# A change to a kernel

A Trainium2 kernel in raw Bass. Each change is traced through the code before it is run; then its result is given, and at the end why.

## The inputs

From the reference program:

~~~python
D_MODEL = 1024
BATCH = 1
SEQ = 512
DEPTH = 1
GRID_W = 64
CTX_LEN = 256
NA_HEADS = 8
NA_HEAD_DIM = 64
NA_WIN_ROWS = 8
NA_WIN_COLS = 16
GLA_HEADS = 4
GLA_DK = 64
GLA_DV = 128
GLA_GATE_RANK = 16
GLA_GATE_TAU = 16.0
GLA_LOG_ALPHA_MIN = -1.0
GLA_CHUNK = 64
ROPE_THETA = 10000.0
D_FF = ((8 * D_MODEL + 3 * 256 - 1) // (3 * 256)) * 256
N_MOD = 6
NORM_EPS = 1e-6
NEG_INF = -1e30
NA_WIDTH = NA_HEADS * NA_HEAD_DIM
GLA_QK_WIDTH = GLA_HEADS * GLA_DK
GLA_V_WIDTH = GLA_HEADS * GLA_DV
IN_SPLITS = (NA_WIDTH, NA_WIDTH, NA_WIDTH, GLA_QK_WIDTH, GLA_QK_WIDTH, GLA_V_WIDTH, GLA_V_WIDTH,
             2 * GLA_GATE_RANK, D_MODEL, D_MODEL)
IN_OFFSETS = tuple(int(o) for o in np.cumsum(IN_SPLITS)[:-1])
D_IN = sum(IN_SPLITS)
DEPTH_2 = 2
MLA_HEADS = 8
MLA_NOPE = 64
MLA_ROPE = 32
MLA_V = 64
MLA_Q_RANK = 256
MLA_KV_RANK = 128
Q_BLOCK = 128
CONV_CH = 512
CONV_WIDTH = 31
RET_HEADS = 4
RET_DK = 128
RET_DV = 256
RET_CHUNK = 128
N_BRANCH = 3
ROPE_BASE = 10000.0
def setup_inputs(seed=0):
    out = dict(first_inputs(seed))
    for name, value in second_inputs(seed + 1).items():
        if name != "x":
            out[name + "_2"] = value
    return out
def setup_inputs(seed=0):
    import zlib
    import numpy as np
    out = dict(_drawn_inputs(seed))
    spreads = {}
    factors = {'na_q_norm_g': 8.0,
     'na_k_norm_g': 8.0,
     'na_rpb': 5.838,
     'gla_norm_g': 4.972,
     'ln_ffn_post_2': 3.261,
     'mla_q_norm_2': 8.0,
     'mla_kv_norm_2': 8.0,
     'conv_ln_g_2': 11.345,
     'conv_ln_b_2': 11.568,
     'ret_gn_g_2': 13.002}
    for name, (base, spread) in spreads.items():
        noise = np.random.default_rng([zlib.crc32(name.encode()), seed]).standard_normal(out[name].shape)
        drawn = base * np.exp(spread * noise) if base else spread * noise
        out[name] = __import__('jax').numpy.asarray(drawn.astype(out[name].dtype))
    for name, factor in factors.items():
        out[name] = (out[name] * factor).astype(out[name].dtype)
    return out
~~~

## The kernel

This version passes the check below. Parts that the changes do not touch are left out, as marked.

~~~python
from contextlib import ExitStack
import numpy as np
import concourse.bass as bass
from concourse import mybir
F32 = mybir.dt.float32
F32R = mybir.dt.float32r
I32 = mybir.dt.int32
ACT = mybir.ActivationFunctionType
ALU = mybir.AluOpType
AX = mybir.AxisListType.X
T = 512
TC = 256
# ... lines 13 to 44 left out
    def up(self, *names):
        self.n += 1
        for name in names:
            self.at[name] = (self.sem, self.n)
        return self.sem, 1
# ... lines 50 to 54 left out
    def wait_ge(self, sem, value):
        if sem is not None and self.seen.get(id(sem), 0) < value:
            self.seen[id(sem)] = value
            self.e.wait_ge(sem, value)
class Dry:
    def then_inc(self, sem, n):
        return self
    def wait_ge(self, sem, n):
        return self
    def matmul(self, *a, **k):
        return self
    def transpose(self, *a, **k):
        return self
    def activation(self, *a, **k):
        return self
    def tensor_tensor(self, *a, **k):
        return self
    def tensor_scalar(self, *a, **k):
        return self
# ... lines 74 to 77 left out
    def tensor_reduce(self, *a, **k):
        return self
    def tensor_copy(self, *a, **k):
        return self
    def reciprocal(self, *a, **k):
        return self
# ... lines 84 to 88 left out
    def take(self, name):
        assert name not in self.place, name
        i = self.free.pop(0)
        self.place[name], self.over[name] = i, self.left.get(i, ())
        return name
    def give(self, name, *over):
        self.left[self.place[name]] = over
        self.free.append(self.place[name])
# ... lines 97 to 99 left out
    for _ in main:
# ... lines 101 to 103 left out
    for _ in range(100000):
# ... lines 105 to 108 left out
class Plan:
    def __init__(self):
        self.steps, self.order = [], []
        self.pages, self.mb, self.sbk = Homes(NPAGE), Homes(4), Homes(4)
        self.loaded = self.split = 0
        self.made = set()
    def step(self, *what):
        self.steps.append(what)
# ... lines 117 to 146 left out
        for _ in range(3):
# ... lines 148 to 162 left out
    def halves(self, x, src, made, lane="vector"):
        self.pages.take((*x, "hi"))
        self.pages.take((*x, "lo"))
        self.step("halves", x, src, made, lane)
        self.pages.give(src, (*x, "hi"), (*x, "lo"))
        return x
# ... lines 169 to 173 left out
        for _ in range(1000):
# ... lines 175 to 179 left out
        for _ in range(1000):
# ... lines 181 to 232 left out
    for _ in range(n):
# ... lines 234 to 238 left out
    for _ in gen:
        pass
def planned():
    p = Plan()
    pages, mb, sbk, step, made = p.pages, p.mb, p.sbk, p.step, p.made
# ... lines 244 to 296 left out
    rc = sqc.rstd(1024, "ones", sbk, True)
    p.w_split(0)
    H, HC = [("H", k) for k in range(8)], [("HC", k) for k in range(8)]
# ... lines 300 to 320 left out
    def evict(dst, bank, width=512, bks=mb):
        pages.take(dst)
        step("evict", dst, bank, width)
        bks.give(bank, dst)
    def to_tokens(dst, src, offs, bks, *need):
        bks.take(("tb", dst))
        pages.take(dst)
        step("to_tokens", dst, src, tuple(offs), need)
        bks.give(("tb", dst), dst)
    ALL4, ALL2 = (0, 128, 256, 384), (0, 128)
# ... lines 331 to 366 left out
    def side_gla():
        yield from p.ready("z")
        for m in range(2):
# ... lines 370 to 422 left out
            pair = (2 * m, 2 * m + 1)
# ... lines 424 to 431 left out
            for h in pair:
                sbk.take(("ob", h))
                pages.take(("og_raw", h))
            step("gla_out", m)
            for h in pair:
# ... lines 437 to 442 left out
            for dr in range(2):
                g = (m, dr)
                pages.give(("E1", g), ("ob", m))
                pages.give(("la", g) if dr else ("P", g), ("ob", m))
# ... lines 447 to 451 left out
        for i in range(6):
# ... lines 453 to 459 left out
            if i >= 2:
                h = i - 2
                yield from p.ready(("og", h))
                step("gla_normed", h)
                pages.give(("r", ("og", h)), ("ogn", h))
                pages.give(("og", h), ("ogf", h))
                p.halves(("o_gla", h), ("og_raw", h), ("ogf", h), "pool")
                made.add(("o_gla", h))
                yield
    def side_na_norm():
        for m in range(4):
            for tag, width in (("kn", 512), ("knc", 256), ("qn", 512)):
# ... lines 472 to 478 left out
                step("na_normed", tag, m, width)
# ... lines 480 to 483 left out
    def main_na():
        for m in range(4):
            yield from p.room(10)
            yield from proj("wk_na", m, H, HC)
            evict(("raw", "kn", m), ("o", "wk_na", m))
            evict(("raw", "knc", m), ("oc", "wk_na", m), 256)
            made.update([("raw", "kn", m), ("raw", "knc", m)])
            if m:
                na_values(m - 1)
# ... lines 493 to 496 left out
            evict(("vnc_f", m), ("oc", "wv_na", m), 256)
            yield from proj("wq_na", m, H)
            evict(("raw", "qn", m), ("o", "wq_na", m))
# ... lines 500 to 502 left out
        na_values(3)
    def na_values(m):
        to_tokens(("vn", m), ("vn_f", m), ALL4, mb, ("vn_f", m))
        to_tokens(("vns", m), ("vn_f", m), (64, 192, 320), mb, ("vn_f", m))
        to_tokens(("vnc", m), ("vnc_f", m), ALL2, mb, ("vnc_f", m))
        pages.give(("vn_f", m), ("tb", ("vns", m)))
        pages.give(("vnc_f", m), ("tb", ("vnc", m)))
        made.add(("vn", m))
    def attention(kind, jobs, ready, scores, after, middle=lambda job: None):
        n = len(jobs)
        for i in range(n + 3):
            if i < n:
# ... lines 515 to 538 stand in the diff
            pages.take(("bias", h, hf))
            step("load_bias", h, hf)
    pages_bias = set()
    def side_na():
        def scores(job):
            h, qt = job
# ... lines 545 to 549 left out
            for x in (h, h + 1):
                sbk.take(("sc", "na", (x, qt)))
            step("na_scores", h // 2, qt)
        def middle(job):
            h, qt = job
            step("na_bias", h, qt)
            if qt % 2 == 1:
                pages.give(("bias", h, qt // 2), ("sb", h, qt))
        def after(job):
            h, qt = job
            m = h // 2
            if h % 2 == 0:
                return
            if qt == 0:
                sbk.take(("nab", m))
            step("na_values", m, qt)
            for x in (h - 1, h):
# ... lines 567 to 575 stand in the diff
                    pages.give((k, m), over)
        jobs = [(2 * m + hp, qt) for m in range(4) for qt in range(4) for hp in range(2)]
        yield from attention("na", jobs, lambda j: ("qn", j[0] // 2) in made and ("vn", j[0] // 2) in made,
                             scores, after, middle)
    def main_og():
        bias_load(0, 0)
        bias_load(1, 0)
        for h in range(4):
            yield from proj("w_og", h, H)
            pages.take(("og", h))
            step("silu_gate", h)
            mb.give(("o", "w_og", h), ("og", h))
            made.add(("og", h))
    def side_mod():
# ... lines 590 to 597 left out
        for c in range(8):
            pages.take(("macc", c))
            for k in range(8):
                i = 32 + 8 * c + k
                step("mod_acc", c, k)
# ... lines 603 to 613 left out
    def main_gates1():
        for m in range(8):
            for nm in ("w_ma", "w_mb"):
                yield from proj(nm, m, H)
                pages.take((nm, m))
                step("tanh_gate", (nm, m), ("o", nm, m))
                mb.give(("o", nm, m), (nm, m))
# ... lines 621 to 627 left out
    def branch_one(key, w, gates, M):
        xs = [(key, m) for m in range(4)]
        for m in range(8):
# ... lines 631 to 634 left out
            if M is not None:
                step("gate_add", ("w_mb", m), g)
                pages.give(g, ("ga", g))
                M.append(p.halves(("M", m), ("w_mb", m), ("ga", g)))
# ... lines 639 to 644 left out
    run(branch_one("o_na", "w_branch_na", "w_ma", M))
# ... lines 646 to 666 left out
    def main_ffn(sfx, xs, on_out, feed, rs=None):
# ... lines 668 to 744 left out
    def layer(l, rs, feed):
        L = str(l)
        X = rs.xs
        def scaled(dst, bank, bks=mb):
            pages.take(dst)
            step("scaled", dst, bank, rs.r)
            bks.give(bank, dst)
        def tanh_scaled(dst, bank, bks=mb):
            pages.take(dst)
            step("tanh_scaled", dst, bank, rs.r)
            bks.give(bank, ("tgs", dst))
        def main_mla():
# ... lines 757 to 759 left out
            yield from p.wide([("w_kv" + L, 0), ("w_cq" + L, 0), ("w_cq" + L, 1), ("w_kpe" + L, 0)], X, None,
                              rs.rms, feed)
# ... lines 762 to 770 left out
            step("rope_scaled", l, rs.r)
            made.add(("down", l))
            for m in range(8):
                step("keep_x", l, m, (*rs.x, m), rs.gain)
                pages.give((*rs.x, m), ("kept", l, m))
        def side_mla():
# ... lines 777 to 786 left out
            xkv = [p.halves(("xkv", l), ("kv", l), ("kvn", l), "pool")]
# ... lines 788 to 790 left out
            for m in range(2):
                step("cq_normed", l, m)
                xq.append(p.halves(("xq", l, m), ("cq", l, m), ("cqn", l, m), "pool"))
# ... lines 794 to 796 left out
            def make(j):
# ... lines 798 to 804 left out
                evict(("mv_f", l, j), ("o", "w_v" + L, j))
# ... lines 806 to 815 left out
                to_tokens(("mv", l, j), ("mv_f", l, j), ALL4, mb, ("mv_f", l, j))
# ... lines 817 to 819 left out
            def after(job):
                _, h, qt = job
                j = h // 2
                if h % 2 == 0:
                    return
                if qt == 0:
                    sbk.take(("mlab", l, j))
                step("mla_values", l, j, qt)
# ... lines 828 to 837 stand in the diff
                              ("mv", l, j)):
                        pages.give(k, over)
                    live.discard(j)
            def maker():
                for j in range(1, 4):
                    yield from make(j)
# ... lines 844 to 850 left out
            def scores(job):
                sbk.take(("sc", "mla", job))
                step("mla_scores", *job)
            mk = maker()
            jobs = [(l, 2 * j + hp, qt) for j in range(4) for qt in range(4) for hp in range(2)]
            for _ in attention("mla", jobs, lambda job: job[1] // 2 in live, scores, after):
                next(mk, None)
                yield
            for _ in mk:
                yield
        def main_conv():
            for m in range(4):
# ... lines 863 to 867 left out
                step("scaled", ("cap", l, m), ("o", "w_ca" + L, m), rs.r)
# ... lines 869 to 888 left out
        def side_conv_norm():
# ... lines 890 to 892 left out
            step("conv_mean", l)
# ... lines 894 to 901 left out
            for m in range(4):
                step("conv_silu", l, m)
                p.halves(("o_conv", l, m), ("conv", l, m), ("cs", l, m), "pool")
# ... lines 905 to 907 left out
        def main_ret(h):
# ... lines 909 to 913 left out
            for i, nm in enumerate(("rk", "rq")):
                yield from proj("w_" + nm + L, h, X)
                dst, o = (nm, l, h), ("o", "w_" + nm + L, h)
# ... lines 917 to 1042 left out
def program(nc, a, out, p):
    with ExitStack() as ctx:
# ... lines 1045 to 1048 left out
        kept = [nc.dram_tensor(f"kept{l}", (128, 8, 512), F32, kind="Internal").ap() for l in range(2)]
        tables = nc.dram_tensor("tables", (4, 128, 512), F32, kind="Internal").ap()
# ... lines 1051 to 1071 left out
        smal = sb("smal", [128, 256])
# ... lines 1073 to 1075 left out
        lin, dot, turn = (Signal(sem(n), at) for n in ("s_linear", "s_dot", "s_turn"))
        whid, acp, fun = (Signal(sem(n), at) for n in ("s_whi", "s_copied", "s_function"))
        vec = Signal(sem("s_vector"), at)
# ... lines 1079 to 1083 left out
        def when(*name):
            return at.get(name, (None, 0)) if counting[0] else at[name]
# ... lines 1086 to 1089 left out
        ident, ones, bones = cst[:, 0, :], cst[:, 1, :], cst[:, 2, :]
# ... lines 1091 to 1094 left out
        gq, lg = smal[:, 64:65], smal[:, 128:144]
# ... lines 1096 to 1098 left out
        def F(name):
            return pageF[p.pages.place[name]][:, :]
        def R(name):
            return pageR[p.pages.place[name]][:, :]
        def bank(name):
            return banks[p.mb.place[name] if name in p.mb.place else 4 + p.sbk.place[name]][:, :]
# ... lines 1105 to 1113 left out
            return R((*x, part))
        def by64(ap):
            return ap.rearrange("p (r c) -> p r c", c=64)
        def by8(ap):
            return ap.rearrange("p (c r) -> p r c", r=8)
        def chunks(ap):
# ... lines 1120 to 1128 stand in the diff
            w = Hand(e)
            count = [0]
            def land_next():
                count[0] += 1
                return land[(count[0] - 1) % NLAND]
            def load(dst, src, *name):
# ... lines 1135 to 1154 left out
            def load_bias(h, hf):
                name = ("bias", h, hf)
                load_page(name, a["bias"][2 * h + hf], F(name).rearrange("p (q k) -> p q k", q=2))
# ... lines 1158 to 1186 left out
            for kind, *what in p.steps:
                if kind in mine:
                    mine[kind](*what)
            e.wait_ge(*stored.last())
        def tensor(e):
            w = Hand(e)
            def clear(name):
                for k in over(name):
                    w.wait_ge(*when(*k))
# ... lines 1196 to 1223 left out
            def warm_up():
# ... lines 1225 to 1227 left out
                t.then_inc(*dot.up(("warm",)))
# ... lines 1229 to 1236 left out
            def square_sum(t, mat, width, n, tail):
# ... lines 1238 to 1245 left out
                i.then_inc(*dot.up(("qm", t)))
            def to_tokens(dst, src, offs, need):
                o, x = bank(("tb", dst)), F(src)
                clear(("tb", dst))
                w.wait_ge(*when("cst"))
                for k in need:
                    w.wait_ge(*when(*k))
                for j, c in enumerate(offs):
                    t = e.transpose(o[:, 128 * j:128 * j + 128], x[:, c:c + 128], ident)
                t.then_inc(*turn.up(("tb", dst)))
            def mod_sum(c):
# ... lines 1257 to 1261 left out
                i.then_inc(*dot.up(("modb2", c)))
            def gla_gate(m):
                w.wait_ge(*when("wal"))
                w.wait_ge(*when("z"))
                for dr in range(2):
                    rows = slice(32 * dr, 32 * dr + 32)
                    clear(("zb", (m, dr)))
                    e.matmul(bank(("zb", (m, dr))), wal[rows, 128 * m:128 * m + 128], F(("z",))[rows, :],
                             start=True, stop=True).then_inc(*dot.up(("zb", (m, dr))))
            def gla_gate_ctx(m):
                w.wait_ge(*when("zc"))
                for dr in range(2):
                    rows = slice(32 * dr, 32 * dr + 32)
                    clear(("zcb", (m, dr)))
                    e.matmul(bank(("zcb", (m, dr)))[:, 0:256], wal[rows, 128 * m:128 * m + 128],
                             F(("zc",))[rows, 0:256], start=True, stop=True).then_inc(*dot.up(("zcb", (m, dr))))
            def gla_state0(m, dr):
# ... lines 1279 to 1288 left out
                i.then_inc(*dot.up(("s0", g)))
            def gla_states(m, dr):
# ... lines 1291 to 1303 left out
                i.then_inc(*dot.up(("u", g)))
            def gla_scores(m, dr):
# ... lines 1306 to 1316 left out
                i.then_inc(*dot.up(("ab", 2 * m, dr), ("ab", 2 * m + 1, dr)))
            def gla_out(m):
                pair = (2 * m, 2 * m + 1)
                for h in pair:
                    clear(("ob", h))
                for dr in range(2):
                    for h in pair:
# ... lines 1324 to 1328 left out
                    i.then_inc(*dot.up(("amu", m, dr)))
                for dr in range(2):
                    g = (m, dr)
                    w.wait_ge(*when("S", g))
                    for c in range(8):
                        sl = slice(64 * c, 64 * c + 64)
                        for hp, h in enumerate(pair):
# ... lines 1336 to 1338 left out
                i.then_inc(*dot.up(("ob", m)))
            def na_scores(m, qt):
                k0 = NA_K0[qt]
                scs = [("sc", "na", (2 * m + hp, qt)) for hp in range(2)]
                for sc in scs:
                    clear(sc)
# ... lines 1345 to 1347 left out
                for part in range(2):
                    for hp, sc in enumerate(scs):
                        rows = slice(64 * hp, 64 * hp + 64)
                        k = F(("knc", m))[rows, 0:256] if part else F(("kn", m))[rows, k0:k0 + 256]
                        i = e.matmul(bank(sc)[:, 256 * part:256 * part + 256],
                                     F(("qn", m))[rows, 128 * qt:128 * qt + 128], k, start=True, stop=True)
                i.then_inc(*dot.up(*scs))
            def na_values(m, qt):
# ... lines 1356 to 1360 left out
                for hp in range(2):
                    w.wait_ge(*when("pt", "na", (2 * m + hp, qt)))
                V, j0 = {0: ("vn", 0), 1: ("vns", 0), 2: ("vns", 1), 3: ("vn", 2)}[qt]
                for j in range(4):
                    v, c = ((V, m), j0 + j) if j < 2 else (("vnc", m), j - 2)
                    for hp in range(2):
                        i = e.matmul(o[64 * hp:64 * hp + 64, 128 * qt:128 * qt + 128],
                                     F(v)[:, 128 * c + 64 * hp:128 * c + 64 * hp + 64],
                                     F(("pt", "na", (2 * m + hp, qt)))[:, 128 * j:128 * j + 128], start=j == 0,
                                     stop=j == 3)
                i.then_inc(*dot.up(("av", "na", m, qt), ("nab", m)))
            def mla_scores(l, h, qt):
                job = ("sc", "mla", (l, h, qt))
                clear(job)
# ... lines 1375 to 1378 left out
                e.matmul(bank(job), F(("qs", l, h))[0:96, 128 * qt:128 * qt + 128], F(("ks", l, h))[0:96, :],
                         start=True, stop=True).then_inc(*dot.up(job))
            def mla_values(l, j, qt):
                o, V = bank(("mlab", l, j)), F(("mv", l, j))
                if qt == 0:
                    clear(("mlab", l, j))
                w.wait_ge(*when("mv", l, j))
                for hp in range(2):
                    w.wait_ge(*when("pt", "mla", (l, 2 * j + hp, qt)))
                for c in range(4):
                    for hp in range(2):
                        i = e.matmul(o[64 * hp:64 * hp + 64, 128 * qt:128 * qt + 128],
                                     V[:, 128 * c + 64 * hp:128 * c + 64 * hp + 64],
# ... lines 1392 to 1397 stand in the diff
                for m in range(4):
                    w.wait_ge(*when("conv", l, m))
                    i = e.matmul(o, ones, F(("conv", l, m)), start=m == 0, stop=m == 3)
                i.then_inc(*dot.up(("cmean", l)))
            def ret_scores(l, h, j):
                clear(("rs", l, h, j))
                w.wait_ge(*when("rq", l, h))
                w.wait_ge(*when("rk", l, h))
                e.matmul(bank(("rs", l, h, j)), F(("rk", l, h))[:, 128 * j:128 * j + 128], F(("rq", l, h)),
                         start=True, stop=True).then_inc(*dot.up(("rs", l, h, j)))
            def ret_values(l, h, i):
                o, V = bank(("ro", l, h, i)), F(("rv", l, h, i))
                clear(("ro", l, h, i))
                w.wait_ge(*when("rvc", l, h, i))
                for j in range(4):
                    w.wait_ge(*when("ra", l, h, j))
                    t = e.matmul(o, V[:, 128 * j:128 * j + 128], F(("ra", l, h, j)), start=j == 0, stop=j == 3)
# ... lines 1415 to 1421 stand in the diff
        def scalar(e):
            w = Hand(e)
            def clear(name):
                for k in over(name):
                    w.wait_ge(*when(*k))
            def silu_c():
                w.wait_ge(*when("prm"))
                w.wait_ge(*when("ccol"))
                e.activation(csil[:, :, :], ccol[:, :, :], ACT.Silu).then_inc(*fun.up(("csil",)))
# ... lines 1431 to 1435 left out
            def square(t, i, src, c0, width, need, scale):
# ... lines 1437 to 1439 left out
                e.activation(F(("q", t, i))[:, 0:width], x, ACT.Square, scale=scale).then_inc(*fun.up(("q", t, i)))
            def warm_ln():
                e.activation(smal[:, 255:256], col("one"), ACT.Ln).then_inc(*fun.up())
            def rstd_act(t, width, scale):
# ... lines 1444 to 1446 left out
                e.activation(r, x, ACT.Ln, scale=scale, bias=col("eps")).then_inc(*fun.up())
                w.wait_ge(*fun.last())
                e.activation(r, r, ACT.Exp, scale=-0.5).then_inc(*fun.up(("re", t)))
                clear(("v", t))
                e.activation(v, x, ACT.Identity, scale=scale, bias=col("eps")).then_inc(*fun.up(("v", t)))
# ... lines 1452 to 1456 left out
            def h_in(k):
                clear(("H", k, "hi"))
                w.wait_ge(*when("hs", k))
                e.activation(R(("H", k, "hi")), F(("ht", k)), ACT.Identity, bias=modc[:, k, 0:1]).then_inc(
# ... lines 1461 to 1463 left out
                e.activation(R(("HC", k))[:, 0:256], F(("hct", k))[:, 0:256], ACT.Identity,
                             bias=modc[:, k, 1:2]).then_inc(*acp.up(("HC", k, "hi")))
            def halves(x, src, made, lane):
                clear((*x, "hi"))
                w.wait_ge(*when(*made))
                e.activation(R((*x, "hi")), F(src), ACT.Copy).then_inc(*acp.up((*x, "hi")))
            def evict(dst, o, width):
                clear(dst)
                w.wait_ge(*when(*o))
                e.activation(F(dst)[:, 0:width], bank(o)[:, 0:width], ACT.Copy).then_inc(*acp.up(dst))
# ... lines 1474 to 1477 left out
            def evict_turned(dst, o):
                clear(dst)
                w.wait_ge(*when(*o))
                e.activation(by8(F(dst)), by64(bank(o)), ACT.Copy).then_inc(*acp.up(dst))
# ... lines 1482 to 1489 left out
            def to_tokens(dst, src, offs, need):
                n = 128 * len(offs)
                clear(dst)
                w.wait_ge(*when("tb", dst))
                e.activation(F(dst)[:, 0:n], bank(("tb", dst))[:, 0:n], ACT.Copy).then_inc(*acp.up(dst))
            def gla_gate(m):
                for g in ((m, 0), (m, 1)):
                    w.wait_ge(*when("lad", g))
                    e.activation(F(("la", g)), F(("la", g)), ACT.Exp, scale=-1.0).then_inc(*fun.up(("lae", g)))
            def gla_gate_ctx(m):
                for g in ((m, 0), (m, 1)):
                    x = F(("lac", g))[:, 0:256]
                    w.wait_ge(*when("lacd", g))
                    e.activation(x, x, ACT.Exp, scale=-1.0).then_inc(*fun.up(("lace", g)))
            def gla_scan(m, dr):
                g = (m, dr)
                w.wait_ge(*when("lae", g))
                e.activation(F(("la", g)), F(("la", g)), ACT.Ln, bias=col("one")).then_inc(*fun.up(("lal", g)))
                w.wait_ge(*when("lace", g))
                x = F(("lac", g))[:, 0:256]
                e.activation(x, x, ACT.Ln, bias=col("one")).then_inc(*fun.up(("lacl", g)))
            def gla_decays(m, dr):
                g = (m, dr)
                P, PC, x = F(("P", g)), F(("PC", g))[:, 0:256], F(("lac", g))[:, 0:256]
                o8 = 8 * (2 * m + dr)
                w.wait_ge(*when("P", g))
                e.activation(smal[:, o8:o8 + 8], chunks(P)[:, :, 63], ACT.Exp).then_inc(*fun.up(("dec", g)))
                if dr == 0:
                    w.wait_ge(*when("PC", g))
                    e.activation(x, PC, ACT.Exp, scale=-1.0, bias=F(("PC", g))[:, 255:256]).then_inc(
                        *fun.up(("aw", g)))
                    B = P
                else:
                    w.wait_ge(*when("x2", g))
                    e.activation(x, x, ACT.Exp).then_inc(*fun.up(("aw", g)))
# ... lines 1525 to 1527 left out
                e.activation(F(("E1", g)), B, ACT.Exp).then_inc(*fun.up(("a1", g)))
                w.wait_ge(*fun.last())
                e.activation(B, B, ACT.Exp, scale=-1.0).then_inc(*fun.up(("a2", g)))
            def gla_out(m):
                for h in (2 * m, 2 * m + 1):
                    clear(("og_raw", h))
# ... lines 1534 to 1544 stand in the diff
                e.activation(by64(F(("o_na_f", m))), by8(bank(("nab", m))), ACT.Copy).then_inc(
                    *acp.up(("o_na_f", m)))
            def silu_gate(h):
                clear(("og", h))
                w.wait_ge(*when("o", "w_og", h))
                e.activation(F(("og", h)), bank(("o", "w_og", h)), ACT.Tanh, scale=0.5).then_inc(*fun.up(("ogt", h)))
            def tanh_gate(dst, o):
                clear(dst)
                w.wait_ge(*when(*o))
                e.activation(F(dst), bank(o), ACT.Tanh, scale=0.5).then_inc(*fun.up(dst))
            def h2_hi(k):
                clear(("H2", k, "hi"))
                w.wait_ge(*when("h2s", k))
                e.activation(R(("H2", k, "hi")), F(("h2t", k)), ACT.Identity, bias=modr[:, 8 + k:9 + k]).then_inc(
                    *acp.up(("H2", k, "hi")))
            def ffn_act(s, og, ou, r):
                clear(s)
                w.wait_ge(*when(*og))
                e.activation(F(s), bank(og), ACT.Silu).then_inc(*fun.up(("fg", s)))
            def ffn_act_scaled(s, og, ou, r):
                w.wait_ge(*when("fg", s))
                e.activation(F(s), F(s), ACT.Silu).then_inc(*fun.up(("fsil", s)))
            def in_hi(gain, m, page, ver):
# ... lines 1568 to 1573 left out
                e.activation(F(q), F(page), ACT.Square).then_inc(*fun.up(q))
            def trig(key):
                an, kk = F(("cos", key)), F(("sin", key))
                w.wait_ge(*when("angle", key))
                e.activation(kk, an, ACT.Sin).then_inc(*fun.up(("sin0", key)))
                w.wait_ge(*fun.last())
                e.activation(an, an, ACT.Abs).then_inc(*fun.up())
                w.wait_ge(*fun.last())
                e.activation(an, an, ACT.Sin, scale=-1.0, bias=col("halfpi")).then_inc(*fun.up(("cos", key)))
            def decay_logs():
                s = smal[:, 144:160]
                e.activation(s, col("decay", 0, 16), ACT.Abs).then_inc(*fun.up())
                w.wait_ge(*fun.last())
                e.activation(s, s, ACT.Exp, scale=-1.0).then_inc(*fun.up())
                w.wait_ge(*fun.last())
                e.activation(s, s, ACT.Ln, bias=col("one")).then_inc(*fun.up(("dlog",)))
            def tanh_scaled(dst, o, r):
                w.wait_ge(*when("tgs", dst))
                e.activation(F(dst), F(dst), ACT.Tanh, scale=0.5).then_inc(*fun.up(dst))
# ... lines 1593 to 1604 left out
            def tap(l, m, n, j):
# ... lines 1606 to 1611 left out
                e.activation(F(("tap", l, n))[:, 0:hi - lo], F(("ca", l, m))[:, lo + s:hi + s], ACT.Copy,
                             scale=col(f"w_dw{l}", 31 * m + j)).then_inc(*fun.up(("tap", l, n)))
            def conv_silu(l, m):
                x = F(("conv", l, m))
                w.wait_ge(*when("cn", l, m))
                e.activation(x, x, ACT.Silu, bias=col(f"cln_b{l}", m)).then_inc(*fun.up(("cs", l, m)))
            def ret_gate(l, h, i):
                clear(("rg", l, h, i))
                w.wait_ge(*when("rgp", l, h, i))
                e.activation(F(("rg", l, h, i)), F(("rgp", l, h, i)), ACT.Tanh, scale=0.5).then_inc(
                    *fun.up(("rg", l, h, i)))
            def ret_decay(l, h):
                w.wait_ge(*when("tDl", l, h))
                e.activation(tabD[:, :], tabD[:, :], ACT.Exp).then_inc(*fun.up(("tD", l, h)))
            mine = {f.__name__: f for f in (
                silu_c, w_split, square, warm_ln, rstd_act, mod_row, h_in, halves, evict, evict_half, evict_turned, evict_z,
                to_tokens, gla_gate, gla_gate_ctx, gla_scan, gla_decays, gla_out, soft_exp, na_out, silu_gate, tanh_gate, h2_hi,
# ... lines 1629 to 1633 left out
        def vector(e):
            w = Hand(e)
            def clear(name):
                for k in over(name):
                    w.wait_ge(*when(*k))
            def after():
                w.wait_ge(*vec.last())
# ... lines 1641 to 1694 left out
            def halves(x, src, made, lane):
                if lane != "vector":
                    return
                clear((*x, "lo"))
                w.wait_ge(*when(*x, "hi"))
                e.tensor_tensor(R((*x, "lo")), F(src), bc(R((*x, "hi"))), ALU.subtract).then_inc(
                    *vec.up((*x, "lo")))
# ... lines 1702 to 1728 left out
            def gla_scan(m, dr):
# ... lines 1730 to 1737 left out
                after()
                e.tensor_tensor_scan(F(("P", g)), smask[:, 0:512], la, 0.0, ALU.mult, ALU.add).then_inc(
                    *vec.up(("P", g)))
                e.tensor_tensor_scan(F(("PC", g))[:, 0:256], smask[:, 512:768], lac, 0.0, ALU.mult,
                                     ALU.add).then_inc(*vec.up(("PC", g)))
            def gla_decays(m, dr):
                g = (m, dr)
                la, P, lac = F(("la", g)), F(("P", g)), F(("lac", g))[:, 0:256]
                o8 = 8 * (2 * m + dr)
                dec = smal[:, o8:o8 + 8]
                B = P
                if dr == 0:
                    at["tB", g] = at.get(("P", g), (None, 0))
                else:
                    B = la
                    after()
                    e.tensor_tensor(la, la, P, ALU.subtract).then_inc(*vec.up())
                    after()
                    e.tensor_tensor(chunks(la), chunks(la), chunks(P)[:, :, 63:64].broadcast_to([128, 8, 64]),
# ... lines 1757 to 1767 left out
                after()
                e.tensor_tensor(chunks(F(("KE", g))), chunks(B), dec.unsqueeze(2).broadcast_to([128, 8, 64]),
# ... lines 1770 to 1779 left out
            def gla_states(m, dr):
# ... lines 1781 to 1783 left out
                for i in range(7):
                    c = 7 - i if dr else i
                    u = bank(("ub", g, c % 2))[:, 128 * (c // 2):128 * (c // 2) + 128]
                    after()
                    e.scalar_tensor_tensor(state(g, c - 1 if dr else c + 1), state(g, c), smal[:, o8 + c:o8 + c + 1], u,
                                           ALU.mult, ALU.add).then_inc(*vec.up(("S", g)))
            def gla_scores(m, dr):
                for h in (2 * m, 2 * m + 1):
                    clear(("am", h, dr))
                    w.wait_ge(*when("ab", h, dr))
                    e.tensor_tensor(blocks(F(("am", h, dr))), blocks(bank(("ab", h, dr))),
                                    masks[dr].unsqueeze(1).broadcast_to([128, 4, 128]), ALU.mult).then_inc(
                                        *vec.up(("am", h, dr)))
            def gla_normed(h):
# ... lines 1798 to 1801 left out
                after()
                w.wait_ge(*when("og", h))
                e.scalar_tensor_tensor(o, o, 0.5, F(("og", h)), ALU.mult, ALU.mult).then_inc(*vec.up(("ogf", h)))
            def na_normed(tag, m, width):
# ... lines 1806 to 1812 left out
                else:
                    e.scalar_tensor_tensor(by8(d), by64(x), g, by64(r), ALU.mult, ALU.mult).then_inc(
                        *vec.up((tag, m)))
            def na_bias(h, qt):
                s = bank(("sc", "na", (h, qt)))[:, 0:256]
                w.wait_ge(*when("bias", h, qt // 2))
                w.wait_ge(*when("sc", "na", (h, qt)))
# ... lines 1820 to 1838 stand in the diff
                e.scalar_tensor_tensor(g, g, 1.0, bank(("o", "w_og", h)), ALU.add, ALU.mult).then_inc(
                    *vec.up(("og", h)))
            def mod_acc(c, k):
                x, acc, s = F(("wmod", 32 + 8 * c + k)), F(("macc", c)), csil[:, k, 0:1]
                w.wait_ge(*when("wmod", 32 + 8 * c + k))
                if k == 0:
# ... lines 1845 to 1854 left out
            def mod_last():
                after()
# ... lines 1857 to 1863 left out
            def gate_add(acc, g):
                after()
# ... lines 1866 to 1890 left out
            def ffn_act_scaled(s, og, ou, r):
# ... lines 1892 to 1898 left out
                after()
# ... lines 1900 to 1935 left out
            def decay_logs():
# ... lines 1937 to 1940 left out
                e.tensor_tensor(lg, s, smal[:, 144:160], ALU.subtract).then_inc(*vec.up(("lg",)))
# ... lines 1942 to 2020 left out
            def conv_mean(l):
# ... lines 2022 to 2032 left out
            def ret_centre(l, h):
                s = [smal[:, 192 + 8 * (h % 2) + 4 * i:196 + 8 * (h % 2) + 4 * i] for i in range(2)]
                for i in range(2):
                    w.wait_ge(*when("rv", l, h, i))
                    e.tensor_reduce(s[i], blocks(F(("rv", l, h, i))), AX, ALU.add).then_inc(*vec.up())
                after()
                e.tensor_tensor(s[0], s[0], s[1], ALU.add).then_inc(*vec.up())
                after()
                for i in range(2):
                    v = blocks(F(("rv", l, h, i)))
                    e.scalar_tensor_tensor(v, s[0].unsqueeze(2).broadcast_to([128, 4, 128]), -1.0 / 256, v, ALU.mult,
# ... lines 2044 to 2049 left out
            def ret_decay(l, h):
# ... lines 2051 to 2056 left out
                after()
                e.scalar_tensor_tensor(tabD[:, :], rA2, lb, tabD[:, :], ALU.mult, ALU.add).then_inc(
                    *vec.up(("tDl", l, h)))
            def ret_scores(l, h, j):
                o0 = 384 - 128 * j
                clear(("ra", l, h, j))
                w.wait_ge(*when("rs", l, h, j))
                w.wait_ge(*when("tD", l, h))
                e.scalar_tensor_tensor(F(("ra", l, h, j)), bank(("rs", l, h, j)), RSC, tabD[:, o0:o0 + 512], ALU.mult,
                                       ALU.mult).then_inc(*vec.up(("ra", l, h, j)))
            def ret_normed(l, h, i):
# ... lines 2068 to 2071 left out
                after()
# ... lines 2073 to 2075 left out
            def post_norm(f, made, gain, prev, r, m, page, ver):
# ... lines 2077 to 2081 left out
                after()
                for k in (("in", prev, m, "hi"), ("in", prev, m, "lo"), ("q", ("in", prev), m)):
                    w.wait_ge(*when(*k))
                e.tensor_tensor(x, x, y, ALU.add).then_inc(*vec.up(ver))
            def ffn_sum(l, m, o):
                x = F(("F2", l, m))
                w.wait_ge(*when(*o))
                w.wait_ge(*when("F2", l, m))
# ... lines 2090 to 2096 stand in the diff
                ret_scores, ret_normed, post_norm, ffn_sum)}
            for kind, *what in p.steps:
                if kind in mine:
                    mine[kind](*what)
        def gpsimd(e):
            w = Hand(e)
            def clear(name):
                for k in over(name):
                    w.wait_ge(*when(*k))
# ... lines 2106 to 2112 left out
            def halves(x, src, made, lane):
                if lane != "pool":
                    return
                clear((*x, "lo"))
                w.wait_ge(*when(*made))
                w.wait_ge(*when(*x, "hi"))
                e.tensor_tensor(R((*x, "lo")), F(src), bc(R((*x, "hi"))), ALU.subtract).then_inc(
                    *low.up((*x, "lo")))
# ... lines 2121 to 2138 left out
            mine = {f.__name__: f for f in (w_split, halves, in_sum, tap)}
            for kind, *what in p.steps:
                if kind in mine:
                    mine[kind](*what)
        for engine in (sync, tensor, scalar, vector, gpsimd):
            engine(Dry())
        for s in (lin, dot, turn, whid, acp, fun, vec, wlod, low, stored, *raw, *land):
# ... lines 2146 to 2179 left out
def na_bias(rpb):
    out = np.full((8, 4, 128, 256), -1e30, np.float32)
    for qt in range(4):
# ... lines 2183 to 2195 left out
    hp = np.concatenate([np.arange(0, 16), np.arange(32, 48), np.arange(16, 32), np.arange(48, 64)])
# ... lines 2197 to 2236 left out
    hp = np.concatenate([np.arange(0, 16), np.arange(32, 48), np.arange(16, 32), np.arange(48, 64)])
# ... lines 2238 to 2304 left out
~~~

## The check

Each version is built for the chip and then run in the instruction-level simulator with its race detector on. The run must end, and the outputs must be finite and agree with the reference within bounds. A version can fail by a data race, a semaphore race, a deadlock, NaN or inf, wrong values, a read of memory that it has not written, or a refusal by the build. The simulator fills memory that was never written with NaN and refuses most reads of bytes that still belong to an earlier tile.

## Change 1, to the kernel above

~~~diff
--- before.py
+++ after.py
@@ -515,24 +515,27 @@
                 while not ready(jobs[i]):
                     yield
                 scores(jobs[i])
-            if 1 <= i <= n:
-                step("soft_norm", kind, jobs[i - 1], (i - 1) % 8)
             yield
             if i < n:
                 j = jobs[i]
                 middle(j)
                 pages.take(("pr", kind, j))
-                step("soft_exp", kind, j, i % 8)
+                step("soft_exp", kind, j, i)
                 sbk.give(("sc", kind, j), ("pr", kind, j))
+            if i % 8 == 0 and i:
+                step("soft_sums", kind, jobs[i - 1], i // 8 - 1)
             if 2 <= i < n + 2:
                 j = jobs[i - 2]
-                to_tokens(("pt", kind, j), ("pr", kind, j), ALL4, sbk, ("prn", kind, j))
+                to_tokens(("pt", kind, j), ("pr", kind, j), ALL4, sbk, ("pr", kind, j))
                 pages.give(("pr", kind, j), ("tb", ("pt", kind, j)))
             yield
             if i >= 3:
                 j = jobs[i - 3]
                 after(j)
             yield
+    def soft_rows(kind, pair, n):
+        sbk.take(("rs", kind, pair))
+        step("soft_rows", kind, pair, n)
     def bias_load(h, hf):
         if h < 8 and (h, hf) not in pages_bias:
             pages_bias.add((h, hf))
@@ -567,9 +570,11 @@
                 pages.give(("pt", "na", (x, qt)), ("av", "na", m, qt))
             if qt == 3:
                 pages.take(("o_na_f", m))
+                soft_rows("na", (m,), m)
                 step("na_out", m)
                 sbk.give(("nab", m), ("o_na_f", m))
-                p.halves(("o_na", m), ("o_na_f", m), ("o_na_f", m), "pool")
+                sbk.give(("rs", "na", (m,)), ("o_na_n", m))
+                p.halves(("o_na", m), ("o_na_f", m), ("o_na_n", m), "pool")
                 made.add(("o_na", m))
                 over = ("av", "na", m, qt)
                 for k in ("qn", "kn", "knc", "vn", "vns", "vnc"):
@@ -828,10 +833,11 @@
                 for x in (h - 1, h):
                     pages.give(("pt", "mla", (l, x, qt)), ("av", "mla", l, j, qt))
                 if qt == 3:
-                    pages.take(("o_mla_f", l, j))
-                    step("evict", ("o_mla_f", l, j), ("mlab", l, j), 512)
-                    sbk.give(("mlab", l, j), ("o_mla_f", l, j))
-                    p.halves(("o_mla", l, j), ("o_mla_f", l, j), ("o_mla_f", l, j), "pool")
+                    soft_rows("mla", (l, j), j)
+                    evict(("o_mla_f", l, j), ("mlab", l, j), 512, sbk)
+                    step("mla_out", l, j)
+                    sbk.give(("rs", "mla", (l, j)), ("o_mla_n", l, j))
+                    p.halves(("o_mla", l, j), ("o_mla_f", l, j), ("o_mla_n", l, j), "pool")
                     made.add(("o_mla", l, j))
                     over = ("av", "mla", l, j, qt)
                     for k in (("ks", l, 2 * j), ("ks", l, 2 * j + 1), ("qs", l, 2 * j), ("qs", l, 2 * j + 1),
@@ -1120,9 +1126,10 @@
             return ap.rearrange("p (c t) -> p c t", t=64)
         def blocks(ap):
             return ap.rearrange("p (j f) -> p j f", j=4)
-        def stat(i):
-            o = 80 + 4 * i
-            return [smal[:, o + x:o + x + 1] for x in range(3)]
+        def top(i):
+            return smal[:, 80 + i % 8:81 + i % 8]
+        def total(i):
+            return smal[:, 208 + i % 16:209 + i % 16]
         def state(g, c):
             return F(("S", g, c // 4))[:, 128 * (c % 4):128 * (c % 4) + 128]
         def sync(e):
@@ -1392,6 +1399,16 @@
                                      F(("pt", "mla", (l, 2 * j + hp, qt)))[:, 128 * c:128 * c + 128], start=c == 0,
                                      stop=c == 3)
                 i.then_inc(*dot.up(("av", "mla", l, j, qt), ("mlab", l, j)))
+            def soft_rows(kind, pair, n):
+                o = bank(("rs", kind, pair))
+                clear(("rs", kind, pair))
+                w.wait_ge(*when("rc", kind, *pair))
+                for qt in range(4):
+                    for hp in range(2):
+                        c = 224 + 8 * (n % 2) + 2 * qt + hp
+                        i = e.matmul(o[64 * hp:64 * hp + 64, 128 * qt:128 * qt + 128],
+                                     smal[:, c:c + 1].broadcast_to([128, 64]), ident, start=True, stop=True)
+                i.then_inc(*dot.up(("rs", kind, pair)))
             def conv_mean(l):
                 o = bank(("cmean", l))
                 clear(("cmean", l))
@@ -1415,7 +1432,8 @@
                 t.then_inc(*dot.up(("ro", l, h, i)))
             mine = {f.__name__: f for f in (
                 mm, mod_mm, warm_up, mod_columns, square_sum, to_tokens, mod_sum, gla_gate, gla_gate_ctx, gla_state0, gla_states, gla_scores,
-                gla_out, na_scores, na_values, mla_scores, mla_values, conv_mean, ret_scores, ret_values)}
+                gla_out, na_scores, na_values, mla_scores, mla_values, soft_rows, conv_mean, ret_scores,
+                ret_values)}
             for kind, *what in p.steps:
                 if kind in mine:
                     mine[kind](*what)
@@ -1534,11 +1552,10 @@
                     w.wait_ge(*when("ob", m))
                     e.activation(F(("og_raw", h)), bank(("ob", h)), ACT.Copy).then_inc(*acp.up(("og_raw", h)))
             def soft_exp(kind, job, i):
-                nm, sm, _ = stat(i)
                 clear(("pr", kind, job))
                 w.wait_ge(*when("mx", kind, job))
-                e.activation(F(("pr", kind, job)), bank(("sc", kind, job)), ACT.Exp, bias=nm, accum_out=sm).then_inc(
-                    *fun.up(("pr", kind, job)))
+                e.activation(F(("pr", kind, job)), bank(("sc", kind, job)), ACT.Exp, bias=top(i),
+                             accum_out=total(i)).then_inc(*fun.up(("pr", kind, job)))
             def na_out(m):
                 clear(("o_na_f", m))
                 w.wait_ge(*when("nab", m))
@@ -1820,19 +1837,25 @@
                 e.tensor_tensor(s, s, F(("bias", h, qt // 2))[:, 256 * (qt % 2):256 * (qt % 2) + 256],
                                 ALU.add).then_inc(*vec.up(("sb", h, qt)))
             def soft_exp(kind, job, i):
-                nm, _, _ = stat(i)
                 w.wait_ge(*when("sc", kind, job))
                 if kind == "na":
                     w.wait_ge(*when("sb", *job))
-                e.tensor_reduce(nm, bank(("sc", kind, job)), AX, ALU.max, negate=True).then_inc(
+                e.tensor_reduce(top(i), bank(("sc", kind, job)), AX, ALU.max, negate=True).then_inc(
                     *vec.up(("mx", kind, job)))
-            def soft_norm(kind, job, i):
-                _, sm, rc = stat(i)
-                P = F(("pr", kind, job))
+            def soft_sums(kind, job, n):
+                o = 8 * (n % 2)
                 w.wait_ge(*when("pr", kind, job))
-                e.reciprocal(rc, sm).then_inc(*vec.up())
-                after()
-                e.tensor_scalar(P, P, rc, None, ALU.mult).then_inc(*vec.up(("prn", kind, job)))
+                e.reciprocal(smal[:, 224 + o:232 + o], smal[:, 208 + o:216 + o]).then_inc(*vec.up(("rc", kind, *job[:-2], job[-2] // 2)))
+            def na_out(m):
+                o, r = F(("o_na_f", m)), bank(("rs", "na", (m,)))
+                w.wait_ge(*when("o_na_f", m))
+                w.wait_ge(*when("rs", "na", (m,)))
+                e.tensor_tensor(by64(o), by64(o), by8(r), ALU.mult).then_inc(*vec.up(("o_na_n", m)))
+            def mla_out(l, j):
+                o = F(("o_mla_f", l, j))
+                w.wait_ge(*when("o_mla_f", l, j))
+                w.wait_ge(*when("rs", "mla", (l, j)))
+                e.tensor_tensor(o, o, bank(("rs", "mla", (l, j))), ALU.mult).then_inc(*vec.up(("o_mla_n", l, j)))
             def silu_gate(h):
                 g = F(("og", h))
                 w.wait_ge(*when("ogt", h))
@@ -2090,7 +2113,7 @@
                 e.tensor_tensor(x, x, bank(o), ALU.add).then_inc(*vec.up(("F2s", l, m)))
             mine = {f.__name__: f for f in (
                 silu_c, square_add, rstd_dve, mod_columns, h_in, halves, rope_gla, gla_gate, gla_gate_ctx, gla_scan, gla_decays, gla_state0,
-                gla_states, gla_scores, gla_normed, na_normed, na_bias, soft_exp, soft_norm, silu_gate, mod_acc,
+                gla_states, gla_scores, gla_normed, na_normed, na_bias, soft_exp, soft_sums, na_out, mla_out, silu_gate, mod_acc,
                 mod_sum, mod_last, gated, gate_add, x_add, h2_hi, h2_lo, ffn_act, ffn_act_scaled, in_lo, in_sum,
                 pos_float, trig, decay_logs, scaled, tanh_scaled, rope_kpe, mla_q, mla_k, rope_scaled, rope_ret,
                 kv_normed, cq_normed, glu, tap, conv_bias, conv_mean, conv_silu, ret_centre, ret_gate, ret_decay,
~~~

### Trace

1. Hunks in order.
- `attention`: drops `soft_norm`, passes raw `i` to `soft_exp`, adds `soft_sums` when `i % 8 == 0 and i`, and makes `to_tokens` need `("pr", kind, j)`. Adds `soft_rows`, which takes an sbk bank `("rs", kind, pair)`.
- `side_na` `after`: adds `soft_rows`, a give of the bank, and halves made by `("o_na_n", m)`.
- `side_mla` `after`: the same with `evict`, `mla_out` and `("o_mla_n", l, j)`.
- Helpers: `stat` goes; `top(i)` is smal column 80 + i%8, `total(i)` is 208 + i%16.
- Tensor: `soft_rows`, eight matmuls from smal 224..239 into the bank, and its table entry.
- Scalar: `soft_exp` uses the two helpers.
- Vector: `soft_exp`, `soft_sums`, `na_out`, `mla_out`, and the table.

2. Is the mathematics kept? Exp rows hold queries on partitions, so a sum is one number per query. The product is now unnormalised, with column 128*qt+n for query n. In `soft_rows` the stationary operand is `smal[:, c:c+1].broadcast_to([128, 64])` and the moving one `ident`; with `lhsT.T @ rhs`, out[d, n] = sum over k of rc[k]*ident[k, n] = rc[n]. It lands at rows 64*hp, columns 128*qt, the same place as `na_values` and `mla_values` write. Scaling after the value product equals scaling before it. Exponents are at most 1 after the max is subtracted, and the key holding the maximum gives 1, so no sum is zero.

3. Do the indices meet? Jobs run m, then qt, then hp, so job index = 8m + 2qt + hp. Job 0 writes column 208, job 7 215, job 8 216, job 15 223, job 16 208. `soft_sums` at i=8 has n=0 and reads 208..215 into 224..231; i=16 gives n=1, 216..223 into 232..239; i=32 gives n=3, the latter again. The loop runs i to 34, so i=32 is reached. `soft_rows` gets n=m (or j) and reads `224 + 8 * (n % 2) + 2 * qt + hp`. First, middle and last trips agree.

4. Do the names meet? `("rc", kind, *job[:-2], job[-2] // 2)` for na job (h, qt) is ("rc", "na", m); tensor waits `when("rc", kind, *pair)` with pair (m,), the same. For mla (l, h, qt) it is ("rc", "mla", l, j), with pair (l, j). `dot.up(("rs", kind, pair))` matches `when("rs", "na", (m,))` and the mla form. The retention key `("rs", l, h, j)` has another length, hence no collision in `place`.

5. Are all eight sums written when the reciprocal reads them? It waits only for the last job's "pr". Every exp increments `fun`, one counter; the last value needs the earlier increments, and ScalarE is strict FIFO in the Trainium skill's PSUM page. Closed by `fun.up(("pr", kind, job))`.

6. The removed `soft_norm` waited on every "pr" on Vector. What now protects `top`? At i=8 the reduce of job 8 writes column 80, before `soft_sums` of that turn, while exp of job 0 read column 80. The reduce waits `when("sc", kind, job)`. Tensor issued those scores at i=8, after `to_tokens` of job 5 at i=7, which waits ("pr", job 5) and so exp 0. For na, scores come in pairs: job 9's are also issued at i=8, and its slot was read by exp 1, still covered. Job 15's are issued at i=14, after job 11's wait. The mla path issues one score per turn, so it has the same margin. At a new attention's start, the last `soft_sums` has waited pr of job 31. Ordered through PE.

7. Can exp 16 overwrite 208 while reciprocal 0 still reads it? Exp 16 waits "mx" 16, a `vec` count beyond the reciprocal's own increment. Ordered. Can reciprocal n=2 overwrite 224..231 before `soft_rows` n=0 has read them? Vector's `na_out` or `mla_out` for pair 0, at i=10, waits "rs" before i=24. Ordered, also across attentions.

8. Does the extra sbk bank fit among four? For na at i=10: scores took 10 and 11, exp 10 gave one back, `to_tokens` took and gave its own. Held: sc 11 and nab, then rs makes three, with no yield before both are given. The earlier peak with two sc and nab is also three. For mla: mlab plus rs is two, the same as mlab plus sc. `free.pop(0)` finds a bank at the old peak, so whoever else takes sbk fits no worse within those moments. `clear(("rs", ...))` waits on signals of steps earlier in the plan.

9. Deadlock? Plan order per engine: `soft_sums` at i=8 waits exp 7 from i=7; `soft_rows` at i=10 waits the reciprocal from i=8; `na_out` follows `soft_rows` in the list. ACT's half of `na_out` waits "nab", from a step before. Halves on ACT and pool wait "o_na_n", made by the step in front. All waits point backwards.

10. In-place `o_na_f`: ACT writes it, `na_out` on Vector waits `when("o_na_f", m)`, and the hi cast waits the new made. Pool waits made and hi. The nab bank is released by ACT's copy, the rs bank by ("o_na_n", m), its only reader. The views `by64(o)` and `by8(r)` match the permutation of ACT's copy from nab. `mla_out` uses plain order, as `evict` does.

11. Operand legality. Each `tensor_tensor` has one SBUF and one PSUM input, within the one-PSUM-input limit of the Trainium skill's PSUM page. The matmul output is 128 fp32 columns in one bank at start partition 0 or 64, K=128, and both operands fp32 at partition 0. Each is a closed single group at disjoint quadrant and columns, so `start=True` clearing bits harms nothing. A zero step on the stationary operand is a plain free-dim step; the skill does not forbid it for fp32. `ident` was waited for by earlier `to_tokens` on this engine. `Dry` has `reciprocal`, `matmul` and `tensor_tensor`.

12. Does smal collide? `ret_centre` ends at 192+8+4+4 = 208, exclusive; `warm_ln` uses 255; gla decays end at 63; ScalarE's half of decay logs ends at 159. New columns 208..239 lie between. Left-out lines may use them or `stat`; nothing printed does.

13. Page reuse of "pr": given with ("tb", pt), the transposes' signal, after PE waited exp. Vector no longer touches the page, so nothing is left unordered.

14. Weighing: no fault was found. The riskiest access is the reduce into `top(i)` eight jobs on, since its direct wait went with `soft_norm`; it is closed by `to_tokens` needing `("pr", kind, j)` ahead of the scores on PE. Remaining doubt lies in hidden smal columns and the broadcast stationary operand. The forecast is a pass.

Verdict before the run: it passes the check (chance of passing: 85 in 100).

### Result

The version passed the check. It also gave the right result on a Trainium2 chip.

## Why change 1 passed

A near version deadlocked:

~~~text
DeadlockException: Deadlock detected!
simulate(): machine quiescent with 47 timeline(s) still parked — deadlock:
  core 0 I-17034: parked on SemWait { wait: SyncWait { sync_type: semaphore, id: 106, ant_name: Some("s_vector"), wait_mode: sem_ge_imm, wait_value: Some(647), wait_reg: None }, receive_overhead_ns: 8 }
  core 0 I-20591: parked on SemWait { wait: SyncWait { sync_type: semaphore, id: 101, ant_name: Some("s_dot"), wait_mode: sem_ge_imm, wait_value: Some(141), wait_reg: None }, receive_overhead_ns: 7 }
[cut]
~~~

From that version to this one:

~~~diff
--- before.py
+++ after.py
@@ -1403,5 +1403,5 @@
                 o = bank(("rs", kind, pair))
                 clear(("rs", kind, pair))
-                w.wait_ge(*when("rc", kind, n))
+                w.wait_ge(*when("rc", kind, *pair))
                 for qt in range(4):
                     for hp in range(2):
@@ -1846,5 +1846,5 @@
                 o = 8 * (n % 2)
                 w.wait_ge(*when("pr", kind, job))
-                e.reciprocal(smal[:, 224 + o:232 + o], smal[:, 208 + o:216 + o]).then_inc(*vec.up(("rc", kind, n)))
+                e.reciprocal(smal[:, 224 + o:232 + o], smal[:, 208 + o:216 + o]).then_inc(*vec.up(("rc", kind, *job[:-2], job[-2] // 2)))
             def na_out(m):
                 o, r = F(("o_na_f", m)), bank(("rs", "na", (m,)))
~~~

The easiest place to break is the name under which the reciprocal is signalled. `soft_sums` gets `n` as `i // 8 - 1`, which runs 0 to 3 anew in each `attention` call, and `layer(l, rs, feed)` makes one for each `l`. `up` does `self.at[name] = (self.sem, self.n)`, so a repeated name keeps only its last count. All engines first run over `Dry()`; afterwards `when` returns `at[name]`, where `tensor` finds the last count that `vector` gave the name.

In the near version both layers signalled `("rc", kind, n)`. The first layer's `soft_rows` would then look up the second layer's reciprocal count. That reciprocal depends on work after the first layer, so the wait closes a cycle. The parks on `s_vector` at 647 and on `s_dot` at 141 are likely those of engines held behind that wait; the message names neither instruction's step.

Here `("rc", kind, *job[:-2], job[-2] // 2)` gives `("rc", "mla", l, j)`, matched by `when("rc", kind, *pair)`, one name per reciprocal. That another engine's wait gets only the last count of a repeated name comes from the code; a repeat is harmless where the last count is the one wanted, as with `("S", g)` in `gla_states`, and deadlocks where the wait for the last count closes a cycle, as in the near version.

The reused columns are safe too: `top` through the tensor engine's wait on `("pr", kind, j)`, `total` through `mx`.

The trace in hindsight. The forecast was right. Step 4 came nearest: it wrote out `("rc", "mla", l, j)` on both sides, which with step 9 rules out the near version's deadlock, but it tested only that the names match, not that the layers need `l` in them. Step 14 therefore ranked `top` first; its ordering argument in step 6 holds.

Step 12 is false in "gla decays end at 63": `o8 = 8 * (2 * m + dr)` is at most 24, so the slice ends at column 31. The conclusion stands.

Step 11's broadcast stationary operand rested on the skill not forbidding it; build, simulator and chip runs settle it here. Step 12 on hidden smal columns, and steps 6 and 8 on order across attentions and other `sbk` users, rested on left-out lines; the pass shows no harm.

To carry over. When a signal moves from a per-job name to a per-group name in a kernel that fills its wait table in a dry pass, check that the new name is unique across layers as well as equal on both sides.
